# A change to a kernel

A Trainium2 kernel in raw Bass for eight cores. Each change is traced through the code before it is run; then its result is given, and at the end why.

## The inputs

From the reference program:

~~~python
D_MODEL = 1024
BATCH = 8
SEQ = 2048
DEPTH = 1
DEC_BATCH = 128
DEC_SEQ = 8
PAST_LEN = 16384
MIX_W = D_MODEL
LRU_W = MIX_W // 2
LRU_HEADS = 8
LRU_HD = LRU_W // LRU_HEADS
LRU_C = 8.0
CONV_W = 4
POOL_W = MIX_W - LRU_W
POOL_WINDOWS = (2, 4, 8, 16)
POOL_GROUPS = len(POOL_WINDOWS)
POOL_GW = POOL_W // POOL_GROUPS
POOL_BUF = max(POOL_WINDOWS) - 1
D_FF = ((8 * D_MODEL // 3 + 127) // 128) * 128
FFN_CONV_W = 3
EPS = 1e-6
def setup_inputs(seed: int = 0) -> dict:
    key = jax.random.key(seed)
    ks = iter(jax.random.split(key, 40))
    f32 = jnp.float32
    def nrm(shape, s):
        return jax.random.normal(next(ks), shape, f32) * s
    L = DEPTH
    a0 = jax.random.uniform(next(ks), (L, LRU_W), f32, 0.9, 0.999)
    s = a0 ** (1.0 / LRU_C)
    lam = jnp.log(s) - jnp.log1p(-s)
    return {
        "x_prompt": nrm((BATCH, SEQ, D_MODEL), 1.0),
        "x_sample": nrm((DEC_BATCH, DEC_SEQ, D_MODEL), 1.0),
        "c_prompt": nrm((BATCH, D_MODEL), 1.0),
        "c_sample": nrm((DEC_BATCH, D_MODEL), 1.0),
        "state_conv": nrm((L, DEC_BATCH, CONV_W - 1, LRU_W), 1.0),
        "state_lru": nrm((L, DEC_BATCH, LRU_W), 0.5),
        "state_pool": nrm((L, DEC_BATCH, POOL_BUF, POOL_W), 1.0),
        "state_ffn_conv": nrm((L, DEC_BATCH, FFN_CONV_W - 1, 2 * D_FF), 1.0),
        "w_ada": nrm((L, D_MODEL, 6 * D_MODEL), D_MODEL ** -0.5),
        "b_ada": nrm((L, 6 * D_MODEL), 0.01),
        "g_pre1": 1.0 + nrm((L, D_MODEL), 0.1),
        "w_in": nrm((L, D_MODEL, 2 * LRU_W + POOL_W), D_MODEL ** -0.5),
        "w_conv": nrm((L, CONV_W, LRU_W), CONV_W ** -0.5),
        "b_conv": nrm((L, LRU_W), 0.01),
        "w_a": nrm((L, LRU_HEADS, LRU_HD, LRU_HD), LRU_HD ** -0.5),
        "b_a": nrm((L, LRU_W), 0.01),
        "w_i": nrm((L, LRU_HEADS, LRU_HD, LRU_HD), LRU_HD ** -0.5),
        "b_i": nrm((L, LRU_W), 0.01),
        "lam": lam,
        "w_pool": nrm((L, POOL_GROUPS, POOL_GW, POOL_GW), POOL_GW ** -0.5),
        "pool_scale": 1.0 + nrm((L, POOL_W), 0.1),
        "w_out": nrm((L, LRU_W + POOL_W, D_MODEL), (LRU_W + POOL_W) ** -0.5),
        "g_post1": 1.0 + nrm((L, D_MODEL), 0.1),
        "g_pre2": 1.0 + nrm((L, D_MODEL), 0.1),
        "w_up": nrm((L, D_MODEL, 2 * D_FF), D_MODEL ** -0.5),
        "w_fconv": nrm((L, FFN_CONV_W, 2 * D_FF), FFN_CONV_W ** -0.5),
        "b_fconv": nrm((L, 2 * D_FF), 0.01),
        "w_down": nrm((L, D_FF, D_MODEL), D_FF ** -0.5),
        "g_post2": 1.0 + nrm((L, D_MODEL), 0.1),
    }
~~~

## The kernel

This version passes the check below. Parts that the changes do not touch are left out, as marked.

~~~python
import numpy as np
from contextlib import ExitStack
import concourse.bass as bass
import concourse.mybir as mybir
from concourse.bass_utils import run_bass_kernel_spmd
F32 = mybir.dt.float32
BF16 = mybir.dt.bfloat16
AF = mybir.ActivationFunctionType
ALU = mybir.AluOpType
NCORES = 8
D = 1024
SEQ = 2048
DFF = 2816
NJ = 22
TM = 512
NPT = SEQ // TM
NT = NPT + 1
# ... lines 18 to 21 left out
HS = 2 + SEQ
HB = HS + 160
HC = HB + 17
# ... lines 25 to 28 left out
V_CONV, V_GATE, V_PSC, V_FFN, V_BADA, V_INVC, NV = 0, 24, 40, 44, 220, 236, 296
SC, SL, SP_, PC, PL, PP, NSM = 0, 192, 256, 1216, 1228, 1232, 1292
# ... lines 31 to 43 left out
        self.sem = sem
        self.n = 0
    def inc(self, ins):
        ins.then_inc(self.sem, 1)
        self.n += 1
        return self.n
def nsub(k):
    return 1 if k == NPT else 4
def has(k, i=0):
    return 0 <= k < NT and i < nsub(k)
def turns(k):
    both = [(1, k + 1, 0), (1, k + 1, 1), (2, k - 1, 0), (2, k - 1, 1), (1, k + 1, 2), (1, k + 1, 3), (2, k - 1, 2), (2, k - 1, 3)]
    return [(n, t, i) for n, t, i in both if has(t, i)]
TURN = {key: n + 1 for n, key in enumerate(key for k in range(-1, NT + 1) for key in turns(k))}
def build_nc():
# ... lines 59 to 85 left out
    with ExitStack() as st:
        def at(name, off, shape, dt=F32):
            return nc.alloc_sbuf_tensor_at("sb_" + name, list(shape), dt, offset=BASE + off)
        def sem(name):
            return st.enter_context(nc.semaphore(name))
        vecs = at("vecs", 0, [128, NV])
        dvec = at("dvec", 1184, [128, 32])
# ... lines 93 to 96 left out
        stM = at("stM", 2080, [128, NSM])
# ... lines 98 to 100 left out
        w_out_sb = at("w_out_sb", 68160, [128, 8, 1024], BF16)
        wg_sb = at("wg_sb", 84544, [128, 8, 128], BF16)
        wpool_sb = at("wpool_sb", 86592, [128, 4, 128], BF16)
        SC1 = at("SC1", 87616, [128, 1024])
# ... lines 105 to 112 stand in the diff
        junk = at("junk", 137600, [128, 1024], BF16)
        hT = at("hT", 140864, [128, 8, TM], BF16)
        thr = at("thr", 149056, [128, 4, TM])
        thi = at("thi", 157248, [128, 4, TM])
# ... lines 117 to 124 stand in the diff
        stage = at("stage", 7936, [128, 2, 8, 1024], BF16)
        bada = at("bada", 40960, [12, 512])
        silu = at("silu", 2080, [128, 8, 17], BF16)
# ... lines 128 to 145 left out
        ps = st.enter_context(nc.psum_tensor("ps", [128, 8, 512], F32))
        d_vecs, d_cst, d_bada, d_sel, d_stm, d_stf = [sem("d_" + n) for n in ("vecs", "cst", "bada", "sel", "stm", "stf")]
        d_gb = [sem("d_gb%d" % i) for i in range(2)]
        d_ada = [sem("d_ada%d" % i) for i in range(2)]
        d_win = [sem("d_win%d" % i) for i in range(2)]
        d_wg, d_wpool, d_wout = sem("d_wg"), sem("d_wpool"), sem("d_wout")
        d_xn = [sem("d_xn%d" % i) for i in range(2)]
        d_x0 = [sem("d_x0%d" % i) for i in range(2)]
        d_xr = [sem("d_xr%d" % i) for i in range(2)]
        d_x1 = [sem("d_x1%d" % i) for i in range(2)]
        d_ms = [sem("d_ms%d" % i) for i in range(2)]
        d_mS1, d_mG, d_mS2 = sem("d_mS1"), sem("d_mG"), sem("d_mS2")
        d_wu = [sem("d_wu%d" % i) for i in range(4)]
        d_wdA, d_wdB, d_G2, d_so = sem("d_wdA"), sem("d_wdB"), sem("d_G2"), sem("d_so")
        d_xl = [sem("d_xl%d" % i) for i in range(4)]
        d_y = [sem("d_y%d" % i) for i in range(4)]
        d_ylast = sem("d_ylast")
        p_ada, p_bin, p_be, p_bc, p_T, p_P, p_X, p_B, p_Gt, p_Z, p_W, p_U, p_D = [
# ... lines 164 to 173 stand in the diff
            o = V_FFN + (h * NJ + j) * 4 + k
            return vecs[:, o:o + 1]
        def hb_gate(gate, q):
            return dvec[:, gate * 4 + q: gate * 4 + q + 1]
        def hcl(q):
            return dvec[:, 12 + q: 13 + q]
# ... lines 180 to 182 left out
        vg3 = vecs[:, V_GATE:V_GATE + 16].rearrange("p (q k) -> p q k", k=4)
        dv4 = dvec[:, 0:16].rearrange("p (k q) -> p k q", q=4)
        def seqs(k):
            return (128, 16, 8) if k == NPT else (TM, 1, TM)
        def v3(ap2d, k):
            return ap2d.rearrange("p (s w) -> p s w", s=seqs(k)[1])
# ... lines 189 to 197 stand in the diff
            return xs if k == NPT else xp[k * TM + i * 128: k * TM + (i + 1) * 128, :]
        def bank2(lo):
            return ps[:, lo:lo + 2, :].rearrange("p a b -> p (a b)")
        def x_rows(k, i):
            if k == 0 and i >= 2:
                return x0b[:, i - 2, :], d_x0[i - 2], 16
            return xn[:, i % 2, :], d_xn[i % 2], 16 * (2 * k + i // 2 if k else 1)
# ... lines 205 to 211 stand in the diff
        def ada_bank(pi):
            return {1: 7, 2: 4, 3: 6}.get(pi, 0)
        def wide_bank(pi):
            return {2: 2, 3: 6}.get(pi, 0)
        def last_turn(k):
            return max(TURN[key] for kk in range(-1, k + 1) for key in turns(kk))
        def u_ji(n):
            j, r = divmod(n, NT)
# ... lines 220 to 243 left out
        def pe_prog(pe):
            need = Need(pe)
            def ada(pi):
# ... lines 247 to 266 left out
                for half in range(2):
                    pe.matmul(ps[0:17, lo + half, :], lhsT=sel[:, 2 * PARTS[pi] + half, :], rhs=bada[:, :], start=True, stop=False)
                    for k in range(8):
                        ins = pe.matmul(ps[0:17, lo + half, :], lhsT=silu[:, k, :], rhs=stage[:, pi % 2, k, half * 512:(half + 1) * 512],
                                        start=False, stop=(k == 7))
                ins.then_inc(p_ada, 1)
            def shift_in(b):
# ... lines 274 to 277 left out
                for c in ((0, 1, 2, 3, 4, 5, 6, 7), (8, 9, 10, 11))[b]:
                    for k in range(8):
                        ins = pe.matmul(ps[:, (6, 0)[b], (c % 8) * 17:(c % 8 + 1) * 17], lhsT=w_in_sb[:, c, k, :], rhs=shT[:, k, :], start=(k == 0), stop=(k == 7))
                ins.then_inc(p_bin, 1)
            def bcast(pi):
                lo = wide_bank(pi)
                need(v_oh, 1)
                need(v_ada, pi + 1)
                for half in range(2):
                    ins = pe.matmul(ps[:, lo + half, :], lhsT=onerow[:, :], rhs=rt[0:17, ROWS[pi] % 2, half * 512:(half + 1) * 512], start=True, stop=True)
                ins.then_inc(p_bc, 1)
            def P(k, g):
                N = seqs(k)[0]
                need(d_win[1], 16)
                need(a_gg, 4 * k + 3 + g // 2)
                for kk in range(8):
                    ins = pe.matmul(ps[:, 2 + g, 0:N], lhsT=w_in_sb[:, 8 + g, kk, :], rhs=hT[:, kk, 0:N], start=(kk == 0), stop=(kk == 7))
                ins.then_inc(p_P, 1)
            def Q(k, q):
                N = seqs(k)[0]
                need(d_win[0], 16)
                if q < 2:
# ... lines 300 to 306 stand in the diff
                for half, sg in ((0, p_X), (1, p_B)):
                    for kk in range(8):
                        ins = pe.matmul(ps[:, 2 + 2 * (q % 2) + half, 0:N], lhsT=w_in_sb[:, 4 * half + q, kk, :], rhs=hT[:, kk, 0:N],
                                        start=(kk == 0), stop=(kk == 7))
                    ins.then_inc(sg, 1)
            def gates(k, q):
                N = seqs(k)[0]
                need(d_wg, 16)
                pe.wait_ge(g_xcb, 4 * k + q + 1)
                need(v_bin, 1)
                need(a_th, 4 * k + q)
# ... lines 318 to 336 stand in the diff
                need(a_Z, 4 * k + 4)
                need(v_mix, 4 * k + 4)
# ... lines 339 to 351 stand in the diff
                kind, k, i = key
                n = TURN[key]
                need(a_id, 1)
                if kind == 1:
                    pe.wait_ge(v_n1, sub(k, i) + 1)
                else:
                    pe.wait_ge(v_n2, sub(k, i) + 1)
                need(a_T, n - 2)
                if k == 1 and kind == 1:
                    need(v_bin, 2)
                if k == 0 and kind == 1:
                    need(a_bc, 1)
                elif key == (2, NPT, 0):
                    need(v_c, 2)
                else:
                    it = k - 1 if kind == 1 else k + 1
                    if it >= 1:
                        need(v_rw, sub(it - 1, 0) + 1)
                tb = turn_bank(n)
                slot = 2 * (kind - 1) + i % 2
                for c in range(8):
                    ins = pe.transpose(out=tb[:, c * 128:(c + 1) * 128], in_=hb[:, slot, c * 128:(c + 1) * 128], identity=identb[:])
                ins.then_inc(p_T, 1)
# ... lines 375 to 381 stand in the diff
                        ins = pe.matmul(ps[:, 4 + h, 0:17], lhsT=wu[:, 0, kk, h, :], rhs=h2T[:, kk, HB:HC], start=(kk == 0), stop=(kk == 7))
                ins.then_inc(p_be, 1)
            def U(n):
                j, i = u_ji(n)
                c0, N = u_cols(i)
                need(d_wu[j % 4], 16 * (j // 4 + 1))
                need(g_ms, 1)
                need(a_T, TURN[2, i, 3] if i < NPT else len(TURN))
# ... lines 390 to 396 stand in the diff
                if n == 3:
                    need(v_rw, NS)
                for h in range(2):
                    need(v_c, 2 * (n - 4) + h + 1)
                    if is_mixed(n - 4):
                        need(v_hs, u_ji(n - 4)[0] + 1)
                    for kk in range(8):
                        ins = pe.matmul(ps[:, 2 * (n % 4) + h, 0:N], lhsT=wu[:, j % 4, kk, h, :], rhs=h2T[:, kk, c0:c0 + N], start=(kk == 0), stop=(kk == 7))
                    ins.then_inc(p_U, 1)
            def Dn(i):
# ... lines 407 to 412 left out
                if i == NS - 1:
                    for half in range(2):
                        for j in range(NJ):
                            wd = wdA[:, j, :] if j < NWA else wdB[:, j - NWA, :]
                            ins = pe.matmul(ps[:, r + half, :], lhsT=fT[:, j, i * 128:(i + 1) * 128], rhs=wd[:, half * 512:(half + 1) * 512],
# ... lines 418 to 420 left out
                for j in range(NJ):
# ... lines 422 to 424 left out
                    for half in range(2):
                        ins = pe.matmul(ps[:, r + half, :], lhsT=fT[:, j, i * 128:(i + 1) * 128], rhs=wd[:, half * 512:(half + 1) * 512],
# ... lines 427 to 432 left out
            for k in range(NT + 1):
                if k < NT:
# ... lines 435 to 449 left out
                    P(k, 2)
                    P(k, 3)
                    if k == 0:
# ... lines 453 to 469 stand in the diff
                    ada(3)
                    bcast(3)
                    ada(4)
            shift_up()
            for n in range(4):
                U(n)
            T((2, NPT, 0))
# ... lines 477 to 480 left out
        def act_prog(act):
            need = Need(act)
            ch = Step(a_ch)
# ... lines 484 to 488 left out
            def norm1(k, i0):
                if not has(k, i0):
                    return
                n = min(2, nsub(k) - i0)
                for i in range(i0, i0 + n):
                    rows, done, cnt = x_rows(k, i)
                    need(a_ch, ch.n)
                    act.wait_ge(done, cnt)
                    c = ch.inc(act.activation(out=junk[:], in_=rows, func=AF.Square, accum_out=stat(S_N1, sub(k, i))))
                rstd(S_N1, sub(k, i0), n, c, a_r1)
            def sqW(k, i):
                if not has(k, i):
                    return
                s = sub(k, i)
                act.wait_ge(p_W, s + 1)
                need(a_ch, ch.n)
                c = ch.inc(act.activation(out=junk[:], in_=bank2(w_bank(k, i)), func=AF.Square, accum_out=stat(S_W, s)))
                rstd(S_W, s, 1, c, a_rW)
            def norm2(k, i):
                if not has(k, i):
                    return
                s = sub(k, i)
                act.wait_ge(v_x1, s + 1)
                need(a_ch, ch.n)
                c = ch.inc(act.activation(out=junk[:], in_=xr[:, i % 2, :], func=AF.Square, accum_out=stat(S_N2, s)))
                rstd(S_N2, s, 1, c, a_r2)
            def evT(key):
# ... lines 516 to 520 left out
                src = turn_bank(n).rearrange("p (c t) -> p c t", c=8)
                if kind == 1:
                    need(p_P, 4 * k)
                    act.copy(out=hT[:, :, i * 128:(i + 1) * 128], in_=src).then_inc(a_T, 1)
                elif k < NPT:
                    need(p_ada, 6)
                    c0 = 2 + k * TM + i * 128
                    act.copy(out=h2T[:, :, c0:c0 + 128], in_=src).then_inc(a_T, 1)
                else:
                    need(g_ms, 1)
                    dst = h2T[:, :, HS:HB].rearrange("p c (s w) -> p c s w", w=10)
                    for c in range(8):
                        ins = act.copy(out=dst[:, c, :, 2:10], in_=src[:, c, :].rearrange("p (s w) -> p s w", w=8))
                    ins.then_inc(a_T, 1)
            def spread(pi, dst):
                act.wait_ge(p_bc, WIDE[pi] + 1)
                act.copy(out=dst[:], in_=bank2(wide_bank(pi))).then_inc(a_bc, 1)
# ... lines 538 to 552 stand in the diff
                need(v_xc, 4 * k + q - 1)
                need(g_tc, 4 * k + q - 1)
                b = 2 + 2 * (q % 2)
                if k < NPT:
                    need(v_bin, 1)
                    act.activation(out=extc[:, q % 2, 3:3 + TM], in_=ps[:, b, :], func=AF.Identity, bias=bF[:, q, 0:1])
                else:
                    act.wait_ge(v_sb, 2 * q + 1)
# ... lines 561 to 563 left out
                act.activation(out=xc[:, q, 0:N], in_=ps[:, b, 0:N], func=AF.Identity, scale=v_conv(q, 3),
                               bias=dvec[:, 24 + q:25 + q] if k < NPT else v_conv(q, 4)).then_inc(a_xc, 1)
                act.wait_ge(p_B, 4 * k + q + 1)
                if k == NPT:
                    act.wait_ge(v_sb, 2 * q + 2)
                act.activation(out=gg[:, q, 0:N], in_=ps[:, b + 1, 0:N], func=AF.Gelu_apprx_tanh,
                               bias=bF[:, 4 + q, 0:1] if k < NPT else 0.0).then_inc(a_gg, 1)
            def tanh(k, q):
                N = seqs(k)[0]
# ... lines 573 to 576 left out
                act.activation(out=thi[:, q, 0:N], in_=ps[:, 7, 0:N], func=AF.Tanh, scale=0.5, bias=hb_gate(1, q)).then_inc(a_th, 1)
            def decay(k, q):
                if not has(k):
                    return
                N = seqs(k)[0]
                act.wait_ge(a_th, 4 * k + q + 1)
                act.activation(out=thr[:, q, 0:N], in_=thr[:, q, 0:N], func=AF.Exp, scale=hcl(q), bias=hcl(q)).then_inc(a_a, 1)
            def mult(k, p):
                if not has(k):
                    return
                N = seqs(k)[0]
                act.wait_ge(g_a2, 4 * k + 2 * p + 2)
                m = mbuf[:, 2 * p:2 * p + 2, 0:N]
                c = ch.inc(act.activation(out=m, in_=m, func=AF.Ln, scale=-1.0, bias=1.0))
                act.wait_ge(a_ch, c)
                act.activation(out=m, in_=m, func=AF.Exp, scale=0.5, bias=LOGHALF).then_inc(a_em, 1)
# ... lines 593 to 600 stand in the diff
                act.activation(out=silu[:], in_=cT, func=AF.Silu).then_inc(a_silu, 1)
                act.copy(out=identb[:], in_=cst[:, C_ID:C_ID + 128]).then_inc(a_id, 1)
            def setup2():
                act.wait_ge(d_vecs, 16)
                c = ch.inc(act.activation(out=dvec[:, 16:20], in_=vg3[:, :, 2], func=AF.Exp, scale=-1.0))
                act.wait_ge(a_ch, c)
                act.activation(out=dvec[:, 20:24], in_=dvec[:, 16:20], func=AF.Ln, scale=1.0, bias=1.0).then_inc(a_dv, 1)
            def shifted_bias(j):
# ... lines 609 to 617 left out
                for h in range(2):
                    src = ps[:, r + h, o:o + 1]
                    act.activation(out=beff[:, j % 2, h:h + 1], in_=src, func=AF.Identity, scale=wsum[:, h, j:j + 1], bias=v_ffn(h, j, 3)).then_inc(a_be, 1)
            def conv0(n):
# ... lines 622 to 624 left out
                for h in range(2):
# ... lines 626 to 628 left out
                    if i == NPT:
                        need(v_hw, j + 1)
                        bias = v_ffn(h, j, 3)
# ... lines 632 to 673 left out
            for k in range(NT):
# ... lines 675 to 680 left out
                tanh(k, 2)
                evP(k, 0)
                evP(k, 1)
# ... lines 684 to 709 stand in the diff
                evT((1, k + 1, 3))
                evT((2, k - 1, 2))
                evT((2, k - 1, 3))
# ... lines 713 to 733 left out
            act.wait_ge(v_F, NS + 1)
            act.dma_start(out=ys[:, 512:1024], in_=x1l[:, (NS - 1) % 4, 512:1024]).then_inc(d_ylast, 16)
            act.wait_ge(d_ylast, 16)
        def dve_prog(v):
            need = Need(v)
            ch = Step(v_ch)
            def setup():
# ... lines 741 to 752 stand in the diff
                v.tensor_scalar(out=dv4[:, 3, :], in0=dvec[:, 20:24], scalar1=-4.0, scalar2=None, op0=ALU.mult).then_inc(v_dv, 1)
            def ev_ada(pi):
                v.wait_ge(p_ada, pi + 1)
                lo = ada_bank(pi)
                if pi in ROWS:
                    src = ps[0:17, lo:lo + 2, :].rearrange("p a b -> p (a b)")
# ... lines 759 to 764 left out
                    if pi in (0, 3):
                        v.scalar_tensor_tensor(out=out, in0=src, scalar=1.0, in1=xr[0:17, r % 2, :], op0=ALU.add, op1=ALU.mult).then_inc(v_ada, 1)
# ... lines 767 to 770 left out
                src = ps[:, lo, 0:136].rearrange("p (c s) -> p c s", c=8)
                o = V_BADA + (0 if pi == 1 else 8)
                bias = vecs[:, o:o + 8].unsqueeze(2).to_broadcast([128, 8, 17])
                v.tensor_tensor(out=shT[:] if pi == 1 else sh2T[:], in0=src, in1=bias, op=ALU.add).then_inc(v_ada, 1)
            def ev_bin(b):
# ... lines 776 to 783 left out
                v.wait_ge(v_ch, c)
                v.tensor_tensor(out=dvec[:, 24:28], in0=dvec[:, 24:28], in1=taps[:, :, 4], op=ALU.add).then_inc(v_bin, 1)
            def seq_bias(c, bank, done, cnt):
                v.wait_ge(done, cnt)
                p3 = v3(ps[:, bank, 0:128], NPT)
                v.tensor_tensor(out=p3, in0=p3, in1=bF[:, c, 1:17].unsqueeze(2).to_broadcast([128, 16, 8]), op=ALU.add).then_inc(v_sb, 1)
            def n1(k, i):
                if not has(k, i):
# ... lines 792 to 795 left out
                else:
                    need(a_bc, 1)
# ... lines 798 to 833 stand in the diff
                x3 = v3(xc[:, q, 0:N], k)
                v.wait_ge(a_xc, 4 * k + q + 1)
                v.wait_ge(g_hc, 4 * k + q + 1)
                c = ch.inc(v.scalar_tensor_tensor(out=x3, in0=ev[:, :, 0:TS], scalar=v_conv(q, 0), in1=x3, op0=ALU.mult, op1=ALU.add))
                v.wait_ge(v_ch, c)
                c = ch.inc(v.scalar_tensor_tensor(out=x3, in0=ev[:, :, 1:1 + TS], scalar=v_conv(q, 1), in1=x3, op0=ALU.mult, op1=ALU.add))
                v.wait_ge(v_ch, c)
                v.scalar_tensor_tensor(out=x3, in0=ev[:, :, 2:2 + TS], scalar=v_conv(q, 2), in1=x3, op0=ALU.mult, op1=ALU.add).then_inc(v_xc, 1)
            def btA(k, q):
                if not has(k):
                    return
                N = seqs(k)[0]
                v.wait_ge(a_th, 4 * k + q + 1)
                need(v_xc, 4 * k + q + 1)
                ch.inc(v.scalar_tensor_tensor(out=thi[:, q, 0:N], in0=thi[:, q, 0:N], scalar=1.0, in1=xc[:, q, 0:N], op0=ALU.add, op1=ALU.mult))
            def btB(k, q):
                if not has(k):
                    return
                N, Sq, TS = seqs(k)
# ... lines 853 to 862 left out
                v.wait_ge(v_ch, c)
                ch.inc(v.tensor_tensor(out=b3[:, :, 0], in0=b3[:, :, 0], in1=tmp, op=ALU.add))
                v.memset(a3[:, :, 0], 0.0).then_inc(v_bt, 1)
            def scan(k, q):
                if not has(k):
                    return
                N = seqs(k)[0]
                v.wait_ge(v_bt, 4 * k + q + 1)
                need(g_hs, 4 * (k - 1) + q + 1)
                init = stM[:, PL + q:PL + q + 1] if k < NPT else 0.0
                v.tensor_tensor_scan(out=xc[:, q, 0:N], data0=thr[:, q, 0:N], data1=thi[:, q, 0:N], initial=init, op0=ALU.mult, op1=ALU.add).then_inc(v_hr, 1)
            def mix(k, q):
                if not has(k):
                    return
                N = seqs(k)[0]
# ... lines 878 to 884 stand in the diff
                s = sub(k, i)
                v.wait_ge(a_rW, s + 1)
                need(*((d_mG, 16) if k == NPT else (a_bc, 2)))
                if s >= 2:
                    need(v_x1, s - 1)
                else:
                    need(d_ms[i % 2], 32)
                    need(p_bc, 3)
                v.scalar_tensor_tensor(out=rt[:, i % 2, :], in0=bank2(w_bank(k, i)), scalar=stat(S_W, s), in1=G1s if k == NPT else G1[:], op0=ALU.mult, op1=ALU.mult).then_inc(v_rw, 1)
                v.wait_ge(v_rw, s + 1)
                v.wait_ge(d_xr[i % 2], 16 * (2 * k + i // 2 + 1))
                v.tensor_tensor(out=xr[:, i % 2, :], in0=rt[:, i % 2, :], in1=xr[:, i % 2, :], op=ALU.add).then_inc(v_x1, 1)
            def n2(k, i):
                if not has(k, i):
                    return
                s = sub(k, i)
                v.wait_ge(a_r2, s + 1)
                need(v_x1, s + 1)
                need(*((d_mS2, 16) if k == NPT else (a_bc, 3)))
                if s >= 2:
                    need(p_T, TURN[(2, k, i - 2) if i >= 2 else (2, k - 1, i + 2)])
                v.scalar_tensor_tensor(out=hb[:, 2 + i % 2, :], in0=xr[:, i % 2, :], scalar=stat(S_N2, s), in1=SC2s[:] if k == NPT else SC2[:], op0=ALU.mult, op1=ALU.mult).then_inc(v_n2, 1)
# ... lines 907 to 959 left out
            v.memset(stM[:, PC:NSM], 0.0).then_inc(v_init, 1)
            setup2()
            for k in range(NT):
# ... lines 963 to 967 left out
                    if k == 0 and q == 2:
                        ev_bin(1)
# ... lines 970 to 996 stand in the diff
                if k == 0:
                    ev_ada(2)
                n1(k + 1, 2)
                n1(k + 1, 3)
                n2(k - 1, 2)
                n2(k - 1, 3)
# ... lines 1003 to 1013 left out
        def pool_prog(g):
            need = Need(g)
# ... lines 1016 to 1041 stand in the diff
                if k < NPT:
                    need(g_tc, 4 * (k - 1) + q + 1)
                    src = stM[:, PC + q * 3: PC + q * 3 + 3].rearrange("p (s r) -> p s r", s=1)
                else:
                    need(d_stm, 16)
                    src = stM[:, SC + q * 48: SC + (q + 1) * 48].rearrange("p (s r) -> p s r", r=3)
                g.tensor_copy(out=conv3(k, q)[:, :, 0:3], in_=src).then_inc(g_hc, 1)
            def tail_c(k, q):
                TS = seqs(k)[2]
                g.wait_ge(a_xc, 4 * k + q + 1)
                g.wait_ge(g_hc, 4 * k + q + 1)
                if k < NPT:
                    dst = stM[:, PC + q * 3: PC + q * 3 + 3].rearrange("p (s r) -> p s r", s=1)
                else:
                    dst = stM[:, SC + q * 48: SC + (q + 1) * 48].rearrange("p (s r) -> p s r", r=3)
                g.tensor_copy(out=dst, in_=conv3(k, q)[:, :, TS:TS + 3]).then_inc(g_tc, 1)
            def xcast(k, q):
                N = seqs(k)[0]
# ... lines 1060 to 1062 left out
            def decay2(k, q):
                if not has(k):
                    return
                N = seqs(k)[0]
# ... lines 1067 to 1098 left out
            g.dma_start(out=wpool_sb[:].rearrange("p k n -> p (k n)"), in_=wpool_d).then_inc(d_wpool, 16)
            ada(2)
            ada(3)
            g.dma_start(out=w_out_sb[:].rearrange("p k n -> p (k n)"), in_=w_out).then_inc(d_wout, 16)
            for k in range(NT):
                if k == 2:
                    g.wait_ge(p_ada, 6)
                    g.wait_ge(v_ada, 5)
                    g.memset(h2T[:, :, HS:HB], 0.0)
                    for r in range(2):
                        g.tensor_scalar(out=h2T[:, :, r], in0=sh2T[:, :, 0], scalar1=-1.0, scalar2=None, op0=ALU.mult)
# ... lines 1110 to 1117 stand in the diff
                tail_c(k, 1)
                halo_c(k, 2)
                halo_c(k, 3)
                xcast(k, 2)
# ... lines 1122 to 1133 stand in the diff
                    decay2(k, q)
                if k == 0:
                    ada(5)
# ... lines 1137 to 1153 left out
        def sp_prog(sp):
# ... lines 1155 to 1225 left out
                load_xn(k + 2, 1)
            sp.wait_ge(v_bt, 4 * NT)
            sp.wait_ge(p_Gt, 4 * NT)
# ... lines 1229 to 1235 stand in the diff
            sample_rows(G2[:, 1, :], 3, d_G2)
            def load_x1(i):
                if i >= 4:
                    sp.wait_ge(d_y[i % 4], 16 * (i // 4))
# ... lines 1240 to 1242 left out
                sp.dma_start(out=x1l[:, i % 4, :], in_=x1scr[i]).then_inc(d_xl[i % 4], 16)
            for i in range(4):
                load_x1(i)
            sp.wait_ge(v_hs, NJ)
            sp.dma_start(out=st_out[:, NSM:NST], in_=stF[:].rearrange("p h j s r -> p (h j s r)")).then_inc(d_so, 16)
            for i in range(NS):
                sp.wait_ge(v_F, i + 1)
# ... lines 1250 to 1273 left out
    vecs = np.zeros((128, NV), f32)
# ... lines 1275 to 1326 left out
        core = cst.copy()
# ... lines 1328 to 1365 left out
~~~

## The check

Each version is built for the chip and then run in the instruction-level simulator with its race detector on. The run must end, and the outputs must be finite and agree with the reference within bounds. A version can fail by a data race, a semaphore race, a deadlock, NaN or inf, wrong values, a read of memory that it has not written, or a refusal by the build. The simulator fills memory that was never written with NaN and refuses most reads of bytes that still belong to an earlier tile.

## Change 1, to the kernel above

~~~diff
--- before.py
+++ after.py
@@ -105,8 +105,8 @@
         SC2 = at("SC2", 91712, [128, 1024])
         G1 = at("G1", 95808, [128, 1024])
         hb = at("hb", 99904, [128, 4, 1024], BF16)
-        mixT = at("mixT", 108096, [128, 8, TM], BF16)
-        pzin = at("pzin", 116288, [128, 4, TM], BF16)
+        mixL = at("mixL", 108096, [128, 4, TM], BF16)
+        mixZ = at("mixZ", 112192, [128, 2, 4, TM], BF16)
         gg = at("gg", 120384, [128, 4, TM])
         xc = at("xc", 128576, [128, 4, TM])
         bF = at("bF", 136768, [128, 12, 17])
@@ -117,8 +117,11 @@
         mbuf = at("mbuf", 165440, [128, 4, TM])
         xcb = at("xcb", 173632, [128, 2, TM], BF16)
         extc = at("extc", 175680, [128, 2, 516])
-        extp = at("extp", 179808, [128, 2, 528])
-        pAB = at("pAB", 184032, [128, 2, 528])
+        pu = at("pu", 179808, [128, 4, 544], BF16)
+        wpn = at("wpn", 184160, [128, 4, 128], BF16)
+        f15 = at("f15", 185184, [128, 4, 32])
+        t15 = at("t15", 185696, [128, 2, 32])
+        pz15 = at("pz15", 185952, [128, 4, 16], BF16)
         xr = at("xr", 188256, [128, 2, 1024])
         xn = at("xn", 196448, [128, 2, 1024])
         rt = at("rt", 204640, [128, 2, 1024])
@@ -164,10 +167,10 @@
             sem("p_" + n) for n in ("ada", "bin", "be", "bc", "T", "P", "X", "B", "Gt", "Z", "W", "U", "D")]
         a_ch, a_silu, a_bc, a_be, a_dv, a_id, a_P, a_xc, a_gg, a_th, a_a, a_em, a_rW, a_r2, a_r1, a_T, a_Z, a_acc, a_gelu, a_rF = [
             sem("a_" + n) for n in ("ch", "silu", "bc", "be", "dv", "id", "P", "xc", "gg", "th", "a", "em", "rW", "r2", "r1", "T", "Z", "acc", "gelu", "rF")]
-        v_ch, v_init, v_oh, v_dv, v_ada, v_bin, v_sb, v_n1, v_xc, v_pz, v_bt, v_hr, v_mix, v_rw, v_x1, v_n2, v_hw, v_hs, v_c, v_FS, v_F = [
-            sem("v_" + n) for n in ("ch", "init", "oh", "dv", "ada", "bin", "sb", "n1", "xc", "pz", "bt", "hr", "mix", "rw", "x1", "n2", "hw", "hs", "c", "FS", "F")]
-        g_hc, g_hp, g_tc, g_tp, g_xcb, g_a2, g_hs, g_ms, g_f = [
-            sem("g_" + n) for n in ("hc", "hp", "tc", "tp", "xcb", "a2", "hs", "ms", "f")]
+        v_ch, v_init, v_oh, v_f15, v_dv, v_ada, v_bin, v_sb, v_n1, v_xc, v_pz, v_bt, v_hr, v_mix, v_rw, v_x1, v_n2, v_hw, v_hs, v_c, v_FS, v_F = [
+            sem("v_" + n) for n in ("ch", "init", "oh", "f15", "dv", "ada", "bin", "sb", "n1", "xc", "pz", "bt", "hr", "mix", "rw", "x1", "n2", "hw", "hs", "c", "FS", "F")]
+        g_hc, g_hp, g_tc, g_tp, g_wn, g_xcb, g_a2, g_hs, g_ms, g_f = [
+            sem("g_" + n) for n in ("hc", "hp", "tc", "tp", "wn", "xcb", "a2", "hs", "ms", "f")]
         def v_conv(q, k):
             return vecs[:, V_CONV + q * 6 + k: V_CONV + q * 6 + k + 1]
         def v_ffn(h, j, k):
@@ -189,9 +192,10 @@
         def conv3(k, q):
             N, Sq, TS = seqs(k)
             return v3(extc[:, q % 2, 0:Sq * (3 + TS)], k)
-        def pool3(k, g):
-            N, Sq, TS = seqs(k)
-            return v3(extp[:, g % 2, 0:Sq * (15 + TS)], k)
+        def pool_rows(k, g, shift):
+            if k < NPT:
+                return pu[:, g, 16 - shift:16 - shift + TM]
+            return pu[:, g, 0:384].rearrange("p (s w) -> p s w", w=24)[:, :, 16 - shift:24 - shift]
         def sub(k, i):
             return 4 * k + i
         def src_x(k, i):
@@ -205,7 +209,7 @@
         def turn_bank(n):
             return ps[:, n % 2, :].bitcast(BF16)
         def w_bank(k, i):
-            return 6 if k == NPT else (0, 6, 2, 4)[i]
+            return 6 if k == NPT else (0, 2, 4, 6)[i]
         PARTS = (1, 0, 2, 4, 3, 5)
         ROWS = {0: 0, 2: 1, 3: 2, 5: 3}
         WIDE = {0: 0, 2: 1, 3: 2}
@@ -300,7 +304,7 @@
                     need(a_T, max(TURN[1, k, i] for i in range(nsub(k))))
                     if k == 1:
                         need(a_bc, 2)
-                    need(v_rw, sub(k - 2, 3) + 1)
+                    need(v_rw, sub(k - 2, 1 + q) + 1)
                     need(a_P, 4 * k)
                 else:
                     need(a_gg, 4 * k + q - 1)
@@ -318,19 +322,32 @@
                 need(a_Z, 4 * k)
                 if k == 1:
                     need(a_bc, 3)
-                need(v_rw, sub(k - 2, 1) + 1)
+                need(v_rw, sub(k - 2, 3) + 1)
                 for gate in range(2):
                     ins = pe.matmul(ps[:, 6 + gate, 0:N], lhsT=wg_sb[:, 2 * q + gate, :], rhs=xcb[:, q % 2, 0:N], start=True, stop=True)
                 ins.then_inc(p_Gt, 1)
             def Z(k, g):
                 N = seqs(k)[0]
+                w = 2 ** (g + 1)
                 need(d_wpool, 16)
-                pe.wait_ge(v_pz, 4 * k + g + 1)
+                need(g_wn, 4)
+                need(g_hp, 4 * k + g + 1)
+                pe.wait_ge(a_P, 4 * k + g + 1)
                 need(a_th, 4 * k + 4)
-                if k >= 1:
-                    need(v_rw, sub(k - 1, 1) + 1)
+                need(v_rw, sub(k - 2, 3) + 1)
                 need(a_Z, 4 * k + g - 1)
-                pe.matmul(ps[:, 6 + g % 2, 0:N], lhsT=wpool_sb[:, g, :], rhs=pzin[:, g, 0:N], start=True, stop=True).then_inc(p_Z, 1)
+                bank = ps[:, 6 + g % 2, :]
+                if k == 0:
+                    need(v_pz, g + 1)
+                    pe.matmul(bank[:, 0:15], lhsT=wpool_sb[:, g, :], rhs=pz15[:, g, 0:15], start=True, stop=True)
+                    lo = 15
+                    for t in range(w):
+                        pe.matmul(bank[:, lo:N], lhsT=wpool_sb[:, g, :], rhs=pu[:, g, 16 + lo - t:16 - t + N], start=(t == 0), stop=False)
+                    pe.matmul(bank[:, lo:N], lhsT=wpn[:, g, :], rhs=pu[:, g, 16 + lo:16 + N], start=False, stop=True).then_inc(p_Z, 1)
+                    return
+                for t in range(w):
+                    pe.matmul(bank[:, 0:N], lhsT=wpool_sb[:, g, :], rhs=pool_rows(k, g, t), start=(t == 0), stop=False)
+                pe.matmul(bank[:, 0:N], lhsT=wpn[:, g, :], rhs=pool_rows(k, g, 0), start=False, stop=True).then_inc(p_Z, 1)
             def W(k, i):
                 lo = w_bank(k, i)
                 need(d_wout, 16)
@@ -339,13 +356,14 @@
                 if lo == 0:
                     need(a_T, last_turn(k))
                     need(v_ada, 6)
-                elif lo == 6:
-                    need(a_th, 4 * min(k + 1, NT - 1) + 4)
-                else:
-                    need(a_P, 4 * min(k + 1, NT - 1) + 4)
+                elif lo < 6:
+                    need(a_P, 4 * min(k + 1, NT - 1) + lo)
+                else:
+                    need(a_Z, 4 * min(k + 1, NT - 1) + 4)
                 for half in range(2):
                     for kk in range(8):
-                        ins = pe.matmul(ps[:, lo + half, :], lhsT=mixT[:, kk, i * 128:(i + 1) * 128], rhs=w_out_sb[:, kk, half * 512:(half + 1) * 512],
+                        rows = mixL[:, kk, :] if kk < 4 else mixZ[:, k % 2, kk - 4, :]
+                        ins = pe.matmul(ps[:, lo + half, :], lhsT=rows[:, i * 128:(i + 1) * 128], rhs=w_out_sb[:, kk, half * 512:(half + 1) * 512],
                                         start=(kk == 0), stop=(kk == 7))
                 ins.then_inc(p_W, 1)
             def T(key):
@@ -375,7 +393,7 @@
             def shift_up():
                 need(d_wu[0], 16)
                 need(g_ms, 1)
-                need(v_rw, sub(NPT - 1, 3) + 1)
+                need(v_rw, sub(NPT - 1, 2) + 1)
                 need(a_P, 4 * NT)
                 for h in range(2):
                     for kk in range(8):
@@ -390,7 +408,7 @@
                 if n == 0:
                     need(a_T, TURN[2, NPT - 1, 3])
                 if n == 1:
-                    need(v_rw, sub(NPT - 1, 3) + 1)
+                    need(v_rw, sub(NPT - 1, 1) + 1)
                     need(a_P, 4 * NT)
                 if n == 2:
                     need(a_be, 3)
@@ -453,17 +471,17 @@
                         ada(2)
                     if k == 1:
                         ada(5)
-                for i in range(4):
+                for i in (0, 1):
                     if has(k - 1, i):
                         W(k - 1, i)
                 if k < NT:
-                    first = [key for key in turns(k) if key[2] < 2]
-                    rest = [key for key in turns(k) if key[2] >= 2]
-                    for key in first:
-                        T(key)
                     for g in range(4):
                         Z(k, g)
-                    for key in rest:
+                for i in (2, 3):
+                    if has(k - 1, i):
+                        W(k - 1, i)
+                if k < NT:
+                    for key in turns(k):
                         T(key)
                 if k == 0:
                     bcast(2)
@@ -538,15 +556,23 @@
             def evP(k, g):
                 N, Sq, TS = seqs(k)
                 act.wait_ge(p_P, 4 * k + g + 1)
-                need(v_pz, 4 * k + g - 1)
-                need(g_tp, 4 * k + g - 1)
-                need(v_init, 1)
+                need(g_hp, 4 * k + g + 1)
+                src = ps[:, 2 + g, 0:N]
                 if k < NPT:
                     need(v_bin, 2)
-                    act.activation(out=extp[:, g % 2, 15:15 + TM], in_=ps[:, 2 + g, :], func=AF.Identity, bias=bF[:, 8 + g, 0:1]).then_inc(a_P, 1)
+                    shift = bF[:, 8 + g, 0:1]
+                    if k == 0:
+                        need(v_f15, 1)
+                        act.activation(out=f15[:, g, 16:32], in_=src[:, 0:16], func=AF.Identity, bias=shift)
+                    if k == NPT - 1:
+                        need(v_init, 1)
+                        act.activation(out=stM[:, PP + g * 15:PP + (g + 1) * 15], in_=src[:, TM - 15:TM], func=AF.Identity, bias=shift)
+                    act.activation(out=pool_rows(k, g, 0), in_=src, func=AF.Identity, bias=shift).then_inc(a_P, 1)
                 else:
                     act.wait_ge(v_sb, 8 + g + 1)
-                    act.copy(out=pool3(k, g)[:, :, 15:15 + TS], in_=v3(ps[:, 2 + g, 0:N], k)).then_inc(a_P, 1)
+                    need(g_tp, g + 1)
+                    act.copy(out=stM[:, SP_ + g * 240: SP_ + (g + 1) * 240].rearrange("p (s r) -> p s r", r=15)[:, :, 7:15], in_=v3(src, k))
+                    act.copy(out=pool_rows(k, g, 0), in_=v3(src, k)).then_inc(a_P, 1)
             def evQ(k, q):
                 N, Sq, TS = seqs(k)
                 act.wait_ge(p_X, 4 * k + q + 1)
@@ -593,8 +619,8 @@
             def evZ(k, g):
                 N = seqs(k)[0]
                 act.wait_ge(p_Z, 4 * k + g + 1)
-                need(p_W, sub(k - 1, nsub(max(k - 1, 0)) - 1) + 1)
-                act.activation(out=mixT[:, 4 + g, 0:N], in_=ps[:, 6 + g % 2, 0:N], func=AF.Identity, scale=vecs[:, V_PSC + g: V_PSC + g + 1]).then_inc(a_Z, 1)
+                need(p_W, sub(k - 2, 3) + 1)
+                act.activation(out=mixZ[:, k % 2, g, 0:N], in_=ps[:, 6 + g % 2, 0:N], func=AF.Identity, scale=dvec[:, 28 + g: 29 + g]).then_inc(a_Z, 1)
             def setup():
                 act.wait_ge(d_cst, 16)
                 cT = cst[:, C_CT:C_CT + 136].rearrange("p (k s) -> p k s", k=8)
@@ -684,26 +710,24 @@
                 tanh(k, 3)
                 evP(k, 2)
                 evP(k, 3)
-                decay(k, 0)
-                decay(k, 1)
+                for q in range(4):
+                    decay(k, q)
                 sqW(k - 1, 0)
-                decay(k, 2)
-                decay(k, 3)
+                mult(k, 0)
                 sqW(k - 1, 1)
-                mult(k, 0)
+                mult(k, 1)
                 norm1(k + 1, 0)
-                mult(k, 1)
+                for g in range(4):
+                    evZ(k, g)
+                sqW(k - 1, 2)
+                norm2(k - 1, 0)
                 evT((1, k + 1, 0))
                 evT((1, k + 1, 1))
-                norm2(k - 1, 0)
+                sqW(k - 1, 3)
                 norm2(k - 1, 1)
-                sqW(k - 1, 2)
-                norm1(k + 1, 2)
-                sqW(k - 1, 3)
                 evT((2, k - 1, 0))
                 evT((2, k - 1, 1))
-                for g in range(4):
-                    evZ(k, g)
+                norm1(k + 1, 2)
                 norm2(k - 1, 2)
                 norm2(k - 1, 3)
                 evT((1, k + 1, 2))
@@ -741,12 +765,15 @@
                 c = ch.inc(v.memset(onerow[:], 0.0))
                 v.wait_ge(v_ch, c)
                 v.memset(onerow[0:1, :], 1.0).then_inc(v_oh, 1)
+                v.memset(f15[:], 0.0).then_inc(v_f15, 1)
             def setup2():
                 v.wait_ge(d_vecs, 16)
                 taps = vecs[:, V_FFN:V_FFN + 176].rearrange("p (h j k) -> p h j k", h=2, k=4)
                 c = ch.inc(v.tensor_tensor(out=wsum[:], in0=taps[:, :, :, 0], in1=taps[:, :, :, 1], op=ALU.add))
                 v.wait_ge(v_ch, c)
                 v.tensor_tensor(out=wsum[:], in0=wsum[:], in1=taps[:, :, :, 2], op=ALU.add)
+                for g in range(4):
+                    v.tensor_scalar(out=dvec[:, 28 + g:29 + g], in0=vecs[:, V_PSC + g:V_PSC + g + 1], scalar1=1.0 / 2 ** (g + 1), scalar2=None, op0=ALU.mult)
                 v.tensor_scalar(out=dv4[:, 0, :], in0=vg3[:, :, 0], scalar1=0.5, scalar2=None, op0=ALU.mult)
                 v.tensor_scalar(out=dv4[:, 1, :], in0=vg3[:, :, 1], scalar1=0.5, scalar2=None, op0=ALU.mult).then_inc(v_dv, 1)
                 v.wait_ge(a_dv, 1)
@@ -798,36 +825,25 @@
                 if sub(k, i) >= 2:
                     need(p_T, TURN[(1, k, i - 2) if i >= 2 else (1, k - 1, i + 2)])
                 v.scalar_tensor_tensor(out=hb[:, i % 2, :], in0=x_rows(k, i)[0], scalar=stat(S_N1, sub(k, i)), in1=SC1[:], op0=ALU.mult, op1=ALU.mult).then_inc(v_n1, 1)
-            def pool_adds(k, g):
-                N, Sq, TS = seqs(k)
+            def pool_first(g):
                 w = 2 ** (g + 1)
-                W = 15 + TS
-                e3 = pool3(k, g)
-                v.wait_ge(a_P, 4 * k + g + 1)
-                v.wait_ge(g_hp, 4 * k + g + 1)
-                need(v_ch, ch.n)
-                need(v_pz, 4 * k + g)
-                cur = e3
+                v.wait_ge(a_P, g + 1)
+                need(v_pz, g)
+                cur = f15[:, g, :]
                 lo = 16 - w
                 for l in range(1, g + 2):
                     sh = 2 ** (l - 1)
                     lo = lo + sh
-                    n3 = v3(pAB[:, l % 2, 0:Sq * W], k)
-                    c = ch.inc(v.tensor_tensor(out=n3[:, :, lo:W], in0=cur[:, :, lo:W], in1=cur[:, :, lo - sh:W - sh], op=ALU.add))
+                    nxt = t15[:, l % 2, :]
+                    c = ch.inc(v.tensor_tensor(out=nxt[:, lo:32], in0=cur[:, lo:32], in1=cur[:, lo - sh:32 - sh], op=ALU.add))
                     v.wait_ge(v_ch, c)
-                    cur = n3
-                need(p_Z, 4 * (k - 1) + g + 1)
-                ins = v.scalar_tensor_tensor(out=v3(pzin[:, g, 0:N], k), in0=cur[:, :, 15:15 + TS], scalar=1.0 / w, in1=e3[:, :, 15:15 + TS],
-                                             op0=ALU.mult, op1=ALU.subtract)
-                if k > 0:
-                    ins.then_inc(v_pz, 1)
-                    return
-                c = ch.inc(ins)
+                    cur = nxt
+                t = t15[:, g % 2, 0:15]
+                c = ch.inc(v.tensor_tensor(out=t, in0=cur[:, 16:31], in1=vecs[:, V_INVC + g * 15: V_INVC + (g + 1) * 15], op=ALU.mult))
                 v.wait_ge(v_ch, c)
-                p15 = pAB[:, g % 2, 0:15]
-                c = ch.inc(v.tensor_tensor(out=p15, in0=cur[:, 0, 15:30], in1=vecs[:, V_INVC + g * 15: V_INVC + (g + 1) * 15], op=ALU.mult))
+                c = ch.inc(v.tensor_tensor(out=t, in0=t, in1=f15[:, g, 16:31], op=ALU.subtract))
                 v.wait_ge(v_ch, c)
-                v.tensor_tensor(out=pzin[:, g, 0:15], in0=p15, in1=e3[:, 0, 15:30], op=ALU.subtract).then_inc(v_pz, 1)
+                v.tensor_scalar(out=pz15[:, g, 0:15], in0=t, scalar1=float(w), scalar2=None, op0=ALU.mult).then_inc(v_pz, 1)
             def conv(k, q):
                 N, Sq, TS = seqs(k)
                 ev = conv3(k, q)
@@ -878,7 +894,7 @@
                 v.wait_ge(v_hr, 4 * k + q + 1)
                 need(a_gg, 4 * k + q + 1)
                 need(p_W, sub(k - 1, nsub(max(k - 1, 0)) - 1) + 1)
-                v.tensor_tensor(out=mixT[:, q, 0:N], in0=xc[:, q, 0:N], in1=gg[:, q, 0:N], op=ALU.mult).then_inc(v_mix, 1)
+                v.tensor_tensor(out=mixL[:, q, 0:N], in0=xc[:, q, 0:N], in1=gg[:, q, 0:N], op=ALU.mult).then_inc(v_mix, 1)
             def resid(k, i):
                 if not has(k, i):
                     return
@@ -970,27 +986,28 @@
                 if k == NPT:
                     for g in range(4):
                         seq_bias(8 + g, 2 + g, p_P, 4 * k + g + 1)
-                for g in range(4):
-                    pool_adds(k, g)
+                if k == 0:
+                    for g in range(4):
+                        pool_first(g)
+                for q in range(4):
+                    btA(k, q)
                 if k == 1:
                     ev_ada(5)
                 resid(k - 1, 0)
-                for q in range(4):
-                    btA(k, q)
-                resid(k - 1, 1)
                 btB(k, 0)
                 btB(k, 1)
                 scan(k, 0)
                 scan(k, 1)
+                resid(k - 1, 1)
                 n1(k + 1, 0)
                 n1(k + 1, 1)
                 btB(k, 2)
                 btB(k, 3)
-                n2(k - 1, 0)
-                n2(k - 1, 1)
                 scan(k, 2)
                 scan(k, 3)
+                n2(k - 1, 0)
                 resid(k - 1, 2)
+                n2(k - 1, 1)
                 resid(k - 1, 3)
                 for q in range(4):
                     mix(k, q)
@@ -1016,26 +1033,23 @@
             def ada(pi):
                 need(p_ada, pi - 1)
                 g.dma_start(out=stage[:, pi % 2], in_=w_ada[PARTS[pi]].rearrange("k p n -> p k n")).then_inc(d_ada[pi % 2], 16)
+            def neg_pool(c):
+                need(d_wpool, 16)
+                g.tensor_scalar(out=wpn[:, c, :], in0=wpool_sb[:, c, :], scalar1=-float(2 ** (c + 1)), scalar2=None, op0=ALU.mult).then_inc(g_wn, 1)
             def halo_p(k, c):
-                need(v_init, 1)
-                need(v_pz, 4 * k + c - 1)
+                if k == 0:
+                    g.memset(pu[:, c, 0:16], 0.0).then_inc(g_hp, 1)
+                    return
+                need(p_Z, 4 * (k - 1) + c + 1)
                 if k < NPT:
-                    need(g_tp, 4 * (k - 1) + c + 1)
-                    src = stM[:, PP + c * 15: PP + (c + 1) * 15].rearrange("p (s r) -> p s r", s=1)
-                else:
-                    need(d_stm, 16)
-                    need(g_tp, 4 * k + c - 1)
-                    src = stM[:, SP_ + c * 240: SP_ + (c + 1) * 240].rearrange("p (s r) -> p s r", r=15)
-                g.tensor_copy(out=pool3(k, c)[:, :, 0:15], in_=src).then_inc(g_hp, 1)
-            def tail_p(k, c):
-                TS = seqs(k)[2]
-                g.wait_ge(a_P, 4 * k + c + 1)
+                    need(a_P, 4 * (k - 1) + c + 1)
+                    g.tensor_copy(out=pu[:, c, 1:16], in_=pu[:, c, TM + 1:TM + 16]).then_inc(g_hp, 1)
+                    return
+                need(d_stm, 16)
+                st3 = stM[:, SP_ + c * 240: SP_ + (c + 1) * 240].rearrange("p (s r) -> p s r", r=15)
+                g.tensor_copy(out=pu[:, c, 0:384].rearrange("p (s w) -> p s w", w=24)[:, :, 1:16], in_=st3).then_inc(g_hp, 1)
                 g.wait_ge(g_hp, 4 * k + c + 1)
-                if k < NPT:
-                    dst = stM[:, PP + c * 15: PP + (c + 1) * 15].rearrange("p (s r) -> p s r", s=1)
-                else:
-                    dst = stM[:, SP_ + c * 240: SP_ + (c + 1) * 240].rearrange("p (s r) -> p s r", r=15)
-                g.tensor_copy(out=dst, in_=pool3(k, c)[:, :, TS:TS + 15]).then_inc(g_tp, 1)
+                g.tensor_copy(out=st3[:, :, 0:7], in_=st3[:, :, 8:15]).then_inc(g_tp, 1)
             def halo_c(k, q):
                 need(v_init, 1)
                 need(v_xc, 4 * k + q - 1)
@@ -1110,8 +1124,8 @@
                     g.tensor_copy(out=h2T[:, :, HB:HC], in_=sh2T[:]).then_inc(g_ms, 1)
                 halo_c(k, 0)
                 halo_c(k, 1)
-                halo_p(k, 0)
-                halo_p(k, 1)
+                for c in range(4):
+                    halo_p(k, c)
                 xcast(k, 0)
                 tail_c(k, 0)
                 xcast(k, 1)
@@ -1122,12 +1136,9 @@
                 tail_c(k, 2)
                 xcast(k, 3)
                 tail_c(k, 3)
-                tail_p(k, 0)
-                tail_p(k, 1)
-                halo_p(k, 2)
-                halo_p(k, 3)
-                tail_p(k, 2)
-                tail_p(k, 3)
+                if k == 0:
+                    for c in range(4):
+                        neg_pool(c)
                 if k == 0:
                     ada(4)
                 for q in range(4):
@@ -1229,7 +1240,7 @@
             sp.wait_ge(g_tc, 4 * NT)
             sp.dma_start(out=stF[:].rearrange("p h j s r -> p (h j s r)"), in_=stf_in).then_inc(d_stf, 16)
             sp.wait_ge(g_hs, 4 * NT)
-            sp.wait_ge(g_tp, 4 * NT)
+            sp.wait_ge(a_P, 4 * NT)
             sp.dma_start(out=st_out[:, 0:NSM], in_=stM[:]).then_inc(d_so, 16)
             sp.wait_ge(p_U, 2 * NU)
             sp.dma_start(out=G2[:, 0, :], in_=modscr[3, 0:1, :].to_broadcast([128, D])).then_inc(d_G2, 16)
~~~

### Trace

1. Hunks in order.
 - Layout: mixT and pzin become mixL and mixZ (two halves). extp and pAB become pu, wpn, f15, t15 and pz15.
 - Semaphores: v_f15 and g_wn are new. pool3 becomes pool_rows.
 - w_bank: rows 0..3 move to banks 0, 2, 4, 6.
 - PE: Q, gates, Z and W waits; Z sums w shifted matmuls; shift_up and U waits; Z now stands between W(k-1,1) and W(k-1,2), with all turns last.
 - ACT: evP writes pu, f15 and stM; evZ writes mixZ with scale dvec[28+g]; a new order.
 - DVE: f15 memset, dvec 28..31, pool_first at k=0 only, mix into mixL, a new order.
 - Pool: neg_pool, and halo_p on pu; tail_p goes.
 - SP: the state store waits on a_P instead of g_tp.

2. Space. mixL is 4*512*2 = 4096 bytes, so it ends at 112192. mixZ is 8192 and ends at 120384, where gg starts. pu is 4*544*2 = 4352 and ends at 184160; wpn 1024 to 185184; f15 512 to 185696; t15 256 to 185952; pz15 128 to 186080, below xr at 188256. dvec has 32 columns; the printed uses stop at 24+q = 27, so 28..31 fit. Later overlays are in omitted lines and are not judged.

3. Pool indices. For a prompt tile, evP writes pu columns 16..527. The halo copy moves 513..527 to 1..15, the last 15 values. Z reads from 16-t with t up to 15, so column 1 is the lowest. At k=0 columns 0..15 are memset. For samples the row width is 24: halo 1..15, data 16..23, read window 16-t..23-t. Column 0 of a row and columns 528..543 are never read.

4. Arithmetic. Z gives wpool*(sum of w shifts) - w*wpool*u, and evZ scales by pool_scale/w, which gives the mean minus u. At k=0 the first 15 columns use pz15, which is (sum*invc - u)*w under the same scale. In pool_first with g=3: w=16, lo runs 0 -> 1, 3, 7, 15, and the result is read at 16..30. With g=0, lo becomes 15 and t15[1] is written from 15. Each level reads only what the previous one wrote. t uses the other half, t15[g%2], and `need(v_pz, g)` closes the reuse by the next group. Rounding u to bf16 is comparable to the former rounding of pzin.

5. Do the two start=True matmuls in one bank at k=0 damage columns 0..14? The Trainium skill's PSUM page says that the start flag clears bits over the bank, not data. The first group is complete before the second begins, and later matmuls touch only 15..511. Columns 0..14 keep their values.

6. pu hazards. The halo for k waits `need(p_Z, 4 * (k - 1) + c + 1)` and a_P; evP waits `need(g_hp, 4 * k + g + 1)`. So ACT rewrites pu after Z(k-1,g) has read it and after the tail copy. Z waits g_hp and a_P. For k=1, g=0: halo on p_Z 1, evP on g_hp 5, Z on a_P 5. The chain has no gap.

7. Sample state. Pool copies st3 into pu, waits g_hp 17+c, moves 8..14 to 0..6 and increments g_tp. ACT waits g_tp g+1 and then writes 7..14. `sp.wait_ge(a_P, 4 * NT)` at 20 therefore follows both. The un-incremented ACT writes into stM and f15 stand before the incremented one in ACT's strict FIFO, as h2T's copies in evT do. The prompt tail goes to stM[PP..] at k=3 after v_init, before a_P 16.

8. New operands. wpn is written by Pool after d_wpool, and Z waits g_wn 4. f15 is memset before v_f15, which ACT waits for. dvec 28..31 is written before the DVE instructions that raise v_dv. Does ACT hold that before evZ? evZ prints no such wait; tanh's omitted lines probably hold it. Apart from them, at k=0 Z(0,g) waits v_pz g+1, raised by DVE in pool_first after setup2, so evZ's p_Z follows the dvec writes transitively. The 3-D moving operand for samples covers 16*8 = 128 elements against 128 output columns.

9. PSUM by bank.
 - Banks 2,3: Q(k,0) waits v_rw of W(k-2,1); W(k-1,1) waits a_P 4k+2.
 - Banks 4,5: Q(k,1) waits v_rw of W(k-2,2); W(k-1,2) waits a_P 4k+4.
 - Banks 6,7: gates wait v_rw of W(k-2,3) and a_Z 4k; Z waits a_th 4k+4; W(k-1,3) waits a_Z 4k+4.
 - Banks 0,1: W(k-1,0) waits the last turn and v_ada 6; turns wait v_rw of row 0.
 sqW's reads come before v_rw through a_rW.

10. W(4,0) also goes to banks 6,7, where W(3,3) lay. It waits a_Z 20 and v_mix 20, and no v_rw 16 is printed in W. Can it overwrite before resid(3,3) reads? On DVE resid(3,3) precedes mix(4,q), and it has `v.wait_ge(v_rw, s + 1)` with s+1 = 16 before continuing. So v_mix 20 implies v_rw 16. Closed by DVE's own wait.

11. Tail: shift_up in banks 4,5 waits W(3,2); U(1) in banks 2,3 waits W(3,1); U(3) in banks 6,7 waits v_rw NS. These match the new w_bank.

12. mixZ: evZ(k) writes half k%2 after p_W of W(k-2,3), while W(k-1) reads the other half. mixL is single, and mix waits p_W of the last row of k-1.

13. Deadlock. ACT evZ(k) needs Z(k), which needs nothing after W(k-1,1). sqW(k-1,2) then follows W(k-1,2). n2(k-1,0) precedes resid(k-1,2) on DVE and needs norm2(k-1,0), which ACT issues after sqW(k-1,2). norm2(k-1,1) follows evT(1,k+1,1), whose turn needs n1(k+1,1), issued earlier on DVE. W(k-1,3) needs only a_Z. mix needs W(k-1,3). At k=1, ev_ada(5) now follows btA(1,3), which needs a_th 8 from gates that precede W. Pool's halo_p(k) waits only on Z(k-1). No cycle.

14. One order depends on omitted code: resid(k-1,2) now precedes n2(k-1,1), and SP's xr reloads are omitted. d_xr is counted per slot, so a reload of slot 0 after n2(k-1,0) serves it; the printed lines show no wait on both rows.

15. Weighing. Every printed hazard closes. The riskiest new access is W(4,0) on banks 6,7, closed by v_mix 20 through DVE's v_rw 16 wait. What remains open is omitted SP ordering and late overlays. A pass is forecast.

Verdict before the run: it passes the check (chance of passing: 77 in 100).

### Result

The version passed the check.

## Why change 1 passed

A near version failed with a data race:

~~~text
RaceCondition: Single-core race (core 0)
WRITE(sb_stM_49) without proper synchronization with prior op READ(sb_stM_49) which is Pool instruction #122, but this WRITE is only synchronized with Pool instructions through #115.
Prior Instruction I-8740 :  PL TensorCopy out=[dt.bfloat16@sb_pu_72_set+1:[[2176, 128], [24, 16], [1, 15]]] in=[dt.float32@sb_stM_49_set+256:[[1292, 128], [1, 240]]]  update:S[g_hp]++1
Current Instruction I-8741 :  PL TensorCopy out=[dt.float32@sb_stM_49_set+256:[[1292, 128], [15, 16], [1, 7]]] in=[dt.float32@sb_stM_49_set+264:[[1292, 128], [15, 16], [1, 7]]]  update:S[g_tp]++1
~~~

From that version to this one:

~~~diff
--- before.py
+++ after.py
@@ -481,6 +481,7 @@
                     if has(k - 1, i):
                         W(k - 1, i)
-                for key in turns(k):
-                    T(key)
+                if k < NT:
+                    for key in turns(k):
+                        T(key)
                 if k == 0:
                     bcast(2)
@@ -1048,4 +1049,5 @@
                 st3 = stM[:, SP_ + c * 240: SP_ + (c + 1) * 240].rearrange("p (s r) -> p s r", r=15)
                 g.tensor_copy(out=pu[:, c, 0:384].rearrange("p (s w) -> p s w", w=24)[:, :, 1:16], in_=st3).then_inc(g_hp, 1)
+                g.wait_ge(g_hp, 4 * k + c + 1)
                 g.tensor_copy(out=st3[:, :, 0:7], in_=st3[:, :, 8:15]).then_inc(g_tp, 1)
             def halo_c(k, q):
~~~

The easiest break is the sample branch of `halo_p`. Pool copies `st3` into `pu`, then writes columns 0..6 of the same rows in place. The write overlaps what the copy reads, and both run on Pool. `g.wait_ge(g_hp, 4 * k + c + 1)` between them holds the write until the copy has completed: for k=4, c=0 it asks for 17, being 16 increments from the four prompt tiles plus this one.

The near version lacked that line. It also lacked the guard `if k < NT:` before the turns, so PE's program held `T((2, NPT, 0))` at k=5 as well as after `shift_up`; that hunk does not touch `stM` and is not what the message reports. Its message names this pair: I-8740 reads `sb_stM_49` from offset 256 and raises `g_hp`; I-8741 writes at offset 256 and raises `g_tp`, and is synchronized with Pool only through #115 while the read is #122. So the rule, from the message, is that Pool program order does not count as an order between a read and a later write of the same bytes.

The Trainium skill's GPSIMD page says completion of one Pool instruction does not hold back the next, though a core starts it only after its own share. Both operands cover 128 partitions, so each core meets its own rows; the pass settles nothing about the chip.

After the move, ACT waits `need(g_tp, g + 1)` before it writes columns 7..14, and SP stores after `a_P` 20.

The trace in hindsight. Step 7 carries the deciding place: it lists the copy, "waits g_hp 17+c" and the move, and 17+c recounts correctly. It did not ask whether the move may overtake the copy's read, and step 15 named W(4,0) as riskiest instead.

Step 13 is false twice. "W(k-1,3) needs only a_Z": W also waits `d_wout` and `v_mix`, the latter 4k here. "halo_p(k) waits only on Z(k-1)": it also waits `a_P` for prompt tiles 1 to 3, and `d_stm` 16 and `g_hp` for samples. Neither adds a cycle. Step 6 gives the `a_P` wait to every halo; for samples only `p_Z` 13+c is there, and it suffices because Z itself waited `a_P`.

Steps 2, 8 and 14 left overlays, tanh's wait and SP's `xr` reloads to omitted lines; the pass shows no fault there in the simulator.

To carry over. When a change makes Pool read a buffer and then overwrite part of it in place, check between the two for a wait that covers the reading instruction, or an explicit drain, since the detector does not take Pool issue order in place of either.
